# A change to a kernel

A Trainium2 kernel in Tile. Each change is traced through the code before it is run; then its result is given, and at the end why.

## The inputs

From the reference program:

~~~python
D_MODEL = 1024
BATCH = 1
SEQ = 1024
DEPTH = 2
RET_HEADS = 4
RET_HEAD_DIM = 128
RET_CHUNK = 128
DSA_HEADS = 8
DSA_HEAD_DIM = 64
DSA_PATTERNS = ((128, 1), (512, 4), (2048, 16))
DSA_BLOCK = 128
T5_BUCKETS = 32
T5_MAX_DIST = 2048
MLSTM_HEADS = 4
MLSTM_HEAD_DIM = 256
MLSTM_CHUNK = 128
MLSTM_CONV = 4
D_FF = 2816
FFN_CONV = 3
LN_EPS = 1e-5
DEEPNORM_ALPHA = (2.0 * DEPTH) ** 0.25
DEEPNORM_BETA = (8.0 * DEPTH) ** -0.25
N_EVEN = (DEPTH + 1) // 2
N_ODD = DEPTH // 2
RET_W = RET_HEADS * RET_HEAD_DIM
DSA_W = DSA_HEADS * DSA_HEAD_DIM
MIX_W_EVEN = RET_W + DSA_W
EVEN_IN = 4 * RET_W + 3 * DSA_W
EVEN_SPLITS = (RET_W, 2 * RET_W, 3 * RET_W, 4 * RET_W, 4 * RET_W + DSA_W, 4 * RET_W + 2 * DSA_W)
MLSTM_W = MLSTM_HEADS * MLSTM_HEAD_DIM
ODD_IN = 4 * MLSTM_W + 2 * MLSTM_HEADS
ODD_SPLITS = (2 * MLSTM_W, 3 * MLSTM_W, 4 * MLSTM_W)
kernel_name = "hybrid_retention_dilated_mlstm_deepnorm"
_drawn_inputs = setup_inputs
def setup_inputs(seed: int = 0) -> dict:
    key = jax.random.key(seed)
    ks = jax.random.split(key, 16)
    f32 = jnp.float32
    def nrm(k, shape, scale):
        return jax.random.normal(k, shape, f32) * scale
    d_in = D_MODEL ** -0.5
    x = nrm(ks[0], (BATCH, SEQ, D_MODEL), 1.0)
    even_scale = np.ones(EVEN_IN, np.float32)
    even_scale[2 * RET_W:3 * RET_W] = DEEPNORM_BETA
    even_scale[4 * RET_W + 2 * DSA_W:] = DEEPNORM_BETA
    even_w_in = nrm(ks[1], (N_EVEN, D_MODEL, EVEN_IN), d_in) * jnp.asarray(even_scale)
    even_w_out = nrm(ks[2], (N_EVEN, MIX_W_EVEN, D_MODEL), MIX_W_EVEN ** -0.5 * DEEPNORM_BETA)
    rel_bias = nrm(ks[3], (T5_BUCKETS, DSA_HEADS), 0.5)
    odd_scale = np.ones(ODD_IN, np.float32)
    odd_scale[2 * MLSTM_W:3 * MLSTM_W] = DEEPNORM_BETA
    odd_w_in = nrm(ks[4], (N_ODD, D_MODEL, ODD_IN), d_in) * jnp.asarray(odd_scale)
    i_bias = nrm(ks[5], (N_ODD, MLSTM_HEADS), 0.1)
    f_bias = jnp.linspace(3.0, 6.0, MLSTM_HEADS, dtype=f32) + nrm(ks[6], (N_ODD, MLSTM_HEADS), 0.1)
    odd_gate_b = jnp.concatenate([i_bias, f_bias], axis=-1)
    odd_conv_w = nrm(ks[7], (N_ODD, MLSTM_CONV, 2 * MLSTM_W), MLSTM_CONV ** -0.5)
    odd_w_out = nrm(ks[8], (N_ODD, MLSTM_W, D_MODEL), MLSTM_W ** -0.5 * DEEPNORM_BETA)
    ffn_w_up = nrm(ks[9], (DEPTH, D_MODEL, 2 * D_FF), d_in * DEEPNORM_BETA)
    ffn_conv_w = nrm(ks[10], (DEPTH, FFN_CONV, D_FF), FFN_CONV ** -0.5)
    ffn_conv_b = nrm(ks[11], (DEPTH, D_FF), 0.02)
    ffn_w_down = nrm(ks[12], (DEPTH, D_FF, D_MODEL), D_FF ** -0.5 * DEEPNORM_BETA)
    ln_g = 1.0 + nrm(ks[13], (DEPTH, 2, D_MODEL), 0.02)
    ln_b = nrm(ks[14], (DEPTH, 2, D_MODEL), 0.02)
    return {"x": x, "even_w_in": even_w_in, "even_w_out": even_w_out, "rel_bias": rel_bias, "odd_w_in": odd_w_in, "odd_gate_b": odd_gate_b, "odd_conv_w": odd_conv_w, "odd_w_out": odd_w_out, "ffn_w_up": ffn_w_up, "ffn_conv_w": ffn_conv_w, "ffn_conv_b": ffn_conv_b, "ffn_w_down": ffn_w_down, "ln_g": ln_g, "ln_b": ln_b}
def setup_inputs(seed=0):
    import zlib
    import numpy as np
    out = dict(_drawn_inputs(seed))
    spreads = {}
    factors = {'rel_bias': 7.818, 'odd_conv_w': 42.984, 'ffn_conv_b': 8.0, 'odd_w_out': 2.743}
    for name, (base, spread) in spreads.items():
        noise = np.random.default_rng([zlib.crc32(name.encode()), seed]).standard_normal(out[name].shape)
        drawn = base * np.exp(spread * noise) if base else spread * noise
        out[name] = __import__('jax').numpy.asarray(drawn.astype(out[name].dtype))
    for name, factor in factors.items():
        out[name] = (out[name] * factor).astype(out[name].dtype)
    return out
~~~

## The kernel

This version passes the check below. Parts that the changes do not touch are left out, as marked.

~~~python
import math
from contextlib import ExitStack, contextmanager
import numpy as np
import concourse.bass as bass
import concourse.tile as tile
from concourse import mybir
from concourse.masks import make_identity
F32 = mybir.dt.float32
F32R = mybir.dt.float32r
AF = mybir.ActivationFunctionType
ALU = mybir.AluOpType
PSUM = bass.MemoryType.PSUM
DRAM = bass.MemoryType.DRAM
P = 128
S = 1024
D = 1024
NT = S // P
KT = D // P
HALF = 512
# ... lines 20 to 24 left out
D_FF = 2816
NF = D_FF // P
# ... lines 27 to 30 left out
GROUPS = (3, 6)
# ... lines 32 to 34 left out
EVEN_FIRST = (4 * RET_HEADS + 8) * P
# ... lines 36 to 75 left out
class Trunk:
    def __init__(self, tc, ctx, cd):
# ... lines 78 to 80 left out
        self.opp = pool("opp", bufs=1)
        self.rawp = pool("rawp", bufs=4)
# ... lines 83 to 91 left out
        self.pending, self.ahead, self.sums = [], [], None
        self.new_operand()
    @contextmanager
    def psum(self, **pools):
        with ExitStack() as ctx:
# ... lines 97 to 101 left out
    def tile4(self, name):
        return self.xp.tile([P, S], F32, name=name, tag="xs")
    def raw(self, shape):
        n = math.prod(shape[1:])
        t = self.rawp.tile([P, RAW], F32, name="raw", tag="raw")[:, 0:n]
# ... lines 107 to 109 left out
    def split(self, raw, shape, tag, pool=None, sub=None, **kw):
# ... lines 111 to 141 left out
    def to_operand(self, xt, t, psum="wide"):
        nc = self.nc
        n = KT // 2 if psum == "narrow" else KT
        for k0 in range(0, KT, n):
# ... lines 146 to 154 left out
            if psum == "keep":
                self.kept[t] = c3(self.tile4("kept"))
                nc.scalar.copy(out=self.kept[t], in_=ps)
# ... lines 158 to 167 left out
    def rstd(self, var, n, eps=None):
        nc = self.nc
        ve = self.small.tile([P, n], F32, name="ve", tag=f"ve{n}")
        if eps is None:
# ... lines 172 to 187 left out
    def norm_step(self, xs, t, gb, dst, operand):
        nc = self.nc
        self.norm(xs[t], gb)
        nc.sync.dma_start(out=dst[t * P:(t + 1) * P, :], in_=xs[t])
        if operand and t >= LAG:
            self.to_operand(xs[t - LAG], t - LAG, operand)
        if operand and t == NT - 1:
            for i in range(NT - LAG, NT):
                self.pending.append(lambda i=i: self.to_operand(xs[i], i, operand))
        if operand == "keep" and t == NT - 1:
            self.pending += [lambda i=i: self.sums_of(i) for i in range(NT // 2)]
    def load_gb(self, pool, tag, g, b):
        out = []
        for ap in (g, b):
            t = pool.tile([P, D], F32, name="gb", tag=tag)
            self.nc.sync.dma_start(out=t, in_=ap.partition_broadcast(P))
            out.append(t)
        return out
    def put(self, h, t, ks, v, sub):
        hi, lo = (o[:, ks, t] for o in self.op[h])
        self.nc.scalar.copy(out=hi, in_=v)
        sub.tensor_sub(out=lo, in0=v, in1=hi)
    def put_reversed(self, h, k, v, sub):
        hi, lo = (c3(o[:, k, :]) for o in self.op[h])
        self.nc.scalar.copy(out=hi, in_=v)
        sub.tensor_sub(out=lo, in0=v, in1=hi)
    def out_weights(self, w_out, dh, place):
        nc, w = self.nc, []
        for k in range(0, KT, 2):
            raw = self.raw([P, 2, HALF])
            nc.sync.dma_start(out=raw, in_=w_out[k * P:(k + 2) * P, dh * HALF:(dh + 1) * HALF].rearrange("(k p) c -> p k c", p=P))
            for i in range(2):
                hi, lo = place(k + i)
                nc.scalar.copy(out=hi, in_=raw[:, i, :])
                nc.vector.tensor_sub(out=lo, in0=raw[:, i, :], in1=hi)
                w.append((hi, lo))
        return w
    def out_half(self, xs, t, w, dh):
        nc = self.nc
        dc = slice(dh * HALF, (dh + 1) * HALF)
        ps = self.pst("mix")
        xh, xl = (o[:, :, t % 4 * P:(t % 4 + 1) * P] for o in self.op[t // 4])
        for k in range(KT):
            hi, lo = w[k]
            nc.tensor.matmul(ps, lhsT=xh[:, k, :], rhs=hi, start=k == 0, stop=False)
            nc.tensor.matmul(ps, lhsT=xh[:, k, :], rhs=lo, start=False, stop=False)
            nc.tensor.matmul(ps, lhsT=xl[:, k, :], rhs=hi, start=False, stop=k == KT - 1)
        nc.vector.scalar_tensor_tensor(out=xs[t][:, dc], in0=xs[t][:, dc], scalar=ALPHA, in1=ps, op0=ALU.mult, op1=ALU.add)
    def out_first(self, w, x_dram, xs):
        for t in range(NT):
            xs.append(self.tile4("xs"))
            self.nc.sync.dma_start(out=xs[t], in_=x_dram[t * P:(t + 1) * P, :])
            self.out_half(xs, t, w, 0)
            yield
    def out_second(self, w_out, first, xs, gb_of, x_after):
        self.open_sums()
        with self.tc.tile_pool(name="outg", bufs=2) as gp:
            gb = self.load_gb(gp, "gb", *gb_of)
            a, b, _ = self.new_sums()
            w = self.out_weights(w_out, 1, lambda k: [x[:, k % 4, :] for x in (a, b)[k // 4]])
            drain(first)
            for t in range(NT):
                self.out_half(xs, t, w, 1)
                self.norm_step(xs, t, gb, x_after, "keep")
    def open_sums(self):
        self.sums, self.kept = ExitStack(), {}
        self.cp = self.sums.enter_context(self.tc.tile_pool(name="comb", bufs=1))
    def new_sums(self):
        return [tuple(self.cp.tile([P, 4, HALF], F32R, name=f"t{n}{i}", tag=f"t{n}{i}") for i in "hl") for n in (1, 2, 3)]
    def sums_of(self, t):
        nc = self.nc
        if t == 0:
            self.tp = self.sums.enter_context(self.tc.tile_pool(name="tmp", bufs=3))
            self.ts = self.new_sums()
        (b11, b21), (b12, b22) = ((x[:, 0:4, :], x[:, 4:8, :]) for x in (self.kept[t], self.kept[t + 4]))
        def difference(x, y, out=None):
            v = self.tp.tile([P, 4, P], F32, name="v", tag="s") if out is None else out
            nc.vector.tensor_sub(out=v, in0=x, in1=y)
            return v
        def put(n, v):
            hi, lo = (x[:, :, t * P:(t + 1) * P] for x in self.ts[n])
            nc.scalar.copy(out=hi, in_=v)
            nc.vector.tensor_sub(out=lo, in0=v, in1=hi)
        v = difference(b12, b11)
        put(0, v)
        u = difference(b22, v)
        put(1, u)
        put(2, difference(b22, b12))
        difference(b21, u, b22)
    def last_sums(self):
        b11, b21, b12, b22 = (self.quadrant(kh, th) for th in range(2) for kh in range(2))
        def last():
            for t in range(4):
                v = self.kept[t + 4][:, 4:8, :]
                hi, lo = (x[:, :, t * P:(t + 1) * P] for x in b12)
                self.nc.scalar.copy(out=hi, in_=v)
                self.nc.vector.tensor_sub(out=lo, in0=v, in1=hi)
        self.pending.append(last)
        return (b11, b21, b22, *self.ts, b12)
    def combine(self, cp, tp):
        nc = self.nc
        b11, b21, b12, b22 = (self.quadrant(kh, th) for th in range(2) for kh in range(2))
        new = lambda n: tuple(cp.tile([P, 4, HALF], F32R, name=f"{n}{i}") for i in "hl")
        t1, t2, t3 = new("t1"), new("t2"), new("t3")
        at = lambda o, i, k: o[i][:, k, :]
        def put(dst, k, v):
            nc.scalar.copy(out=at(dst, 0, k), in_=v)
            nc.vector.tensor_sub(out=at(dst, 1, k), in0=v, in1=at(dst, 0, k))
        def difference(a, b, k):
            v, e = (tp.tile([P, HALF], F32, name=n, tag="s") for n in "ve")
            nc.vector.tensor_sub(out=v, in0=at(a, 0, k), in1=at(b, 0, k))
            nc.vector.tensor_sub(out=e, in0=at(a, 1, k), in1=at(b, 1, k))
            nc.vector.tensor_add(out=v, in0=v, in1=e)
            return v
        for k in range(4):
            v = difference(b12, b11, k)
            put(t1, k, v)
            u = tp.tile([P, HALF], F32, name="u", tag="s")
            nc.vector.tensor_sub(out=u, in0=at(b22, 0, k), in1=v)
            nc.vector.tensor_add(out=u, in0=u, in1=at(b22, 1, k))
# ... lines 308 to 312 left out
        self.pending.append(rest)
        return b11, b21, b22, t1, t2, t3, b12
    def pair_raw(self, w, c0):
# ... lines 316 to 318 left out
        for b in range(2):
            raw = self.raw([P, 4, 2 * P])
            self.nc.sync.dma_start(out=raw, in_=w[4 * b * P:4 * (b + 1) * P, c0:c0 + 2 * P].rearrange("(k p) c -> p k c", p=P))
            raws.append(raw)
# ... lines 323 to 325 left out
    def pair_direct(self, w, c0, out, wide):
        nc = self.nc
        A = self.quads(self.pair_raw(w, c0))
        slabs = [[self.split(A[a][b], [P, 4, P], "w") for b in range(2)] for a in range(2)]
        for th in range(2):
            c = slice(th * HALF, (th + 1) * HALF)
            if wide:
                both = self.pj.tile([P, 2, HALF], F32, name="up", tag="pj")
            for a in range(2):
                ps = both[:, a, :] if wide else self.pst("up")
                for b in range(2):
                    self.product(ps, slabs[a][b], self.quadrant(b, th), b == 0, b == 1)
                nc.scalar.copy(out=out[a][:, c], in_=ps)
                self.flush(2 - a)
    def pair_tokens(self, w, c0, out):
        nc = self.nc
        parts = [self.split(raw[:, k:k + 2, :], [P, 2, 2 * P], "w", sub=nc.gpsimd if k else nc.vector) for raw in self.pair_raw(w, c0) for k in (0, 2)]
        for th in range(2):
            hi, lo = self.op[th]
            for t0 in (0, 2):
                ps = self.pst("up").rearrange("p (n c) -> p n c", n=2)
                for t in range(2):
                    for k in range(KT):
                        wh, wl = (x[:, k % 2, :] for x in parts[k // 2])
                        tt = slice((t0 + t) * P, (t0 + t + 1) * P)
                        nc.tensor.matmul(ps[:, t, :], lhsT=hi[:, k, tt], rhs=wh, start=k == 0, stop=False)
                        nc.tensor.matmul(ps[:, t, :], lhsT=hi[:, k, tt], rhs=wl, start=False, stop=False)
                        nc.tensor.matmul(ps[:, t, :], lhsT=lo[:, k, tt], rhs=wh, start=False, stop=k == KT - 1)
                for a in range(2):
                    nc.scalar.copy(out=c3(out[a])[:, 4 * th + t0:4 * th + t0 + 2, :], in_=ps[:, :, a * P:(a + 1) * P])
                self.flush(2 - t0 // 2)
    def pair_seven(self, w, c0, out, B, tp):
        nc = self.nc
        b11, b21, b22, t1, t2, t3, nt4 = B
        A = self.quads(self.pair_raw(w, c0))
        first, second = slice(0, HALF), slice(HALF, S)
        def total(op, n, x, y):
            t = tp.tile([P, 4, P], F32, name=n, tag="s")
            getattr(nc.vector, op)(out=t, in0=x, in1=y)
            return t
        def kept(n, ps):
            t = tp.tile([P, HALF], F32, name=n, tag="c")
            nc.scalar.copy(out=t, in_=ps)
            return t
        def times(x, y, ps=None):
            start = ps is None
            if start:
                ps = self.pst("up")
            self.product(ps, self.split(x, [P, 4, P], "w"), y, start, True, not start)
            return ps
        u = times(A[0][0], b11)
        m1 = kept("m1", u)
        nc.vector.tensor_add(out=out[0][:, first], in0=m1, in1=times(A[0][1], b21))
        s1 = total("tensor_add", "s1", A[1][0], A[1][1])
        s2 = total("tensor_sub", "s2", s1, A[0][0])
        times(s2, t2, u)
        u2 = kept("u2", u)
        v = times(s1, t1)
        m5 = kept("m5", v)
        times(total("tensor_sub", "s3", A[0][0], A[1][0]), t3, u)
        nc.vector.tensor_add(out=out[1][:, second], in0=m5, in1=u)
        times(total("tensor_sub", "s4", A[0][1], s2), b22, v)
        nc.vector.tensor_add(out=out[0][:, second], in0=u2, in1=v)
        self.flush()
        times(A[1][1], nt4, u)
        nc.scalar.copy(out=out[1][:, first], in_=u)
    def project_pairs(self, w, jobs, sink, aside=iter(()), tokens=False):
        new = lambda: [self.tile4("out") for _ in range(2)]
        next(aside, None)
        out = new()
        if self.sums:
            self.pair_direct(w, jobs[0], out, False)
            B = self.last_sums()
            sink(jobs[0] // P, out)
            with self.sums:
                for c0 in jobs[1:]:
                    out = new()
                    self.pair_seven(w, c0, out, B, self.tp)
                    sink(c0 // P, out)
                self.flush()
            self.sums = None
            return
        if tokens:
            self.pair_tokens(w, jobs[0], out)
        else:
            self.pair_direct(w, jobs[0], out, False)
        sink(jobs[0] // P, out)
        drain(aside)
        with self.tc.tile_pool(name="comb", bufs=1) as cp, self.tc.tile_pool(name="tmp", bufs=3) as tp:
            out = new()
            if tokens:
                self.pair_tokens(w, jobs[1], out)
            else:
                self.pair_direct(w, jobs[1], out, True)
            B = self.combine(cp, tp)
            sink(jobs[1] // P, out)
            for c0 in jobs[2:]:
                out = new()
                self.pair_seven(w, c0, out, B, tp)
                sink(c0 // P, out)
            self.flush()
    def ffn(self, layer, x_dram, w_up, par, w_down, gb_of, out):
        nc, tc = self.nc, self.tc
        col = lambda k, f: par[:, k * NF + f:k * NF + f + 1]
        act = self.act
        ts = {}
        def act_sums(j, o):
            (a11, a21), (a12, a22) = ([x[:, 0:HALF], x[:, HALF:]] for x in o)
            t = self.tp.tile([P, 4, HALF], F32, name="as", tag="as", bufs=1)
            nc.vector.tensor_add(out=t[:, 0, :], in0=a21, in1=a22)
            nc.vector.tensor_sub(out=t[:, 1, :], in0=t[:, 0, :], in1=a11)
            nc.vector.tensor_sub(out=t[:, 2, :], in0=a11, in1=a21)
            nc.vector.tensor_sub(out=t[:, 3, :], in0=a12, in1=t[:, 1, :])
            nc.sync.dma_start(out=self.act_sums[j], in_=t)
        def sink(f, o):
            for i in range(2):
                if f < NF:
                    t = ts[f + i] = self.tile4("t")
                    nc.scalar.activation(out=t, in_=o[i], func=AF.Identity, scale=col(2, f + i), bias=col(3, f + i))
                    for s in (1, 2):
                        nc.vector.scalar_tensor_tensor(out=t[:, s:], in0=o[i][:, :S - s], scalar=col(2 - s, f + i), in1=t[:, s:], op0=ALU.mult, op1=ALU.add)
                    nc.scalar.activation(out=t, in_=t, func=AF.Silu)
                else:
                    nc.vector.tensor_mul(out=o[i], in0=o[i], in1=ts.pop(f + i - NF))
                    nc.sync.dma_start(out=act[f + i - NF], in_=o[i])
            if NF <= f < NF + 2 * PAIRS:
                act_sums((f - NF) // 2, o)
        jobs = [g * D_FF + f * P for f in range(0, NF, 2) for g in range(2)]
        self.project_pairs(w_up, jobs, sink)
        self.ffn_down(layer, x_dram, w_down, gb_of, out)
    def ffn_down(self, layer, x_dram, w_down, gb_of, out):
        nc, tc = self.nc, self.tc
        act = self.act
        with tc.tile_pool(name="two", bufs=1) as ep, tc.tile_pool(name="sums", bufs=3) as tp, tc.tile_pool(name="gb", bufs=2) as gp:
            xs = []
            quads, kept, parts, a = {}, {}, {}, {}
            tags = ("", "op00", "op01", "op10", "op11", "two0", "two1", "op00", "op01")
            def load(j):
                rows = slice(2 * j, 2 * j + 2)
                if j == 0:
                    t = [self.raw([P, S]) for _ in range(4)]
                    for i in range(2):
                        nc.sync.dma_start(out=t[i], in_=act[2 * j + i])
                        nc.sync.dma_start(out=t[2 + i], in_=w_down[(2 * j + i) * P:(2 * j + i + 1) * P, :])
                else:
                    b = (ep if "two" in tags[j] else self.opp).tile([P, 4, S], F32, name="pair", tag=tags[j])
                    nc.sync.dma_start(out=b[:, 0:2, :], in_=act[rows].rearrange("f p s -> p f s"))
                    nc.sync.dma_start(out=b[:, 2:4, :], in_=w_down[2 * j * P:2 * (j + 1) * P, :].rearrange("(f p) d -> p f d", p=P))
                    t = [b[:, i, :] for i in range(4)]
                h = lambda x: [x[:, 0:HALF], x[:, HALF:]]
# ... lines 476 to 482 stand in the diff
                if j not in quads:
                    load(j)
                (a11, a21), (a12, a22), (b11, b12), (b21, b22) = quads[j]
                def difference(x, y, tag="s", **kw):
# ... lines 487 to 492 stand in the diff
                    x, y = a22, difference(b21, kept[j])
                elif i == 5:
                    x, y = a.pop((i, j)), difference(b12, b11)
                    kept[j] = difference(b22, y, tag="t2", bufs=max(GROUPS))
                elif i == 6:
                    x, y = a.pop((i, j)), kept[j]
                else:
                    x, y = a.pop((i, j)), b22 if i == 3 else difference(b22, b12)
                parts[i, j] = [self.split(v, [P, HALF], "w") for v in (x, y)]
            def add(row, c, t, v, first=False):
                dst = xs[4 * row + t][:, c * HALF:(c + 1) * HALF]
                if first:
                    nc.vector.scalar_tensor_tensor(out=dst, in0=dst, scalar=ALPHA, in1=v, op0=ALU.mult, op1=ALU.add)
                else:
                    nc.vector.tensor_add(out=dst, in0=dst, in1=v)
            chains = {1: ("u", 0, 0), 5: ("v", 1, 1), 6: ("u", 0, 1), 3: ("v", 0, 1), 7: ("u", 1, 1), 2: ("w", 0, 0), 4: ("u", 1, 0)}
            groups = [range(sum(GROUPS[:n]), sum(GROUPS[:n + 1])) for n in range(len(GROUPS))]
            steps = [(groups[0], i, j) for j in groups[0] for i in (1, 5)]
# ... lines 511 to 519 stand in the diff
            for _, i, j in steps[:ahead]:
                prepare(i, j)
            banks = {}
            for n, (g, i, j) in enumerate(steps):
                if n + LEAD < len(steps):
# ... lines 525 to 533 stand in the diff
                if begin:
                    if (chain == "u") == (g is groups[0]):
                        banks[chain] = [v[:, m, :] for v in [self.pj.tile([P, 2, HALF], F32, name="dn", tag="pj") for _ in range(2)] for m in range(2)]
                    else:
                        banks[chain] = [self.pst("dn") for _ in range(4)]
                (ah, al), (bh, bl) = parts.pop((i, j))
                for t in range(4):
                    tt = slice(t * P, (t + 1) * P)
                    ps = banks[chain][t]
                    nc.tensor.matmul(ps, lhsT=ah[:, tt], rhs=bh, start=begin, stop=False, skip_group_check=more)
                    nc.tensor.matmul(ps, lhsT=ah[:, tt], rhs=bl, start=False, stop=False, skip_group_check=more)
                    nc.tensor.matmul(ps, lhsT=al[:, tt], rhs=bh, start=False, stop=j == g[-1], skip_group_check=more)
                if j == g[-1]:
                    done = {(0, 0): 1, (1, 1): 5, (0, 1): 6, (1, 0): 4}
                    for t in range(4):
                        add(row, c, t, banks[chain][t], g is groups[0] and done[row, c] == i)
                    if i in (4, 3, 2):
                        del banks[chain]
            acts = {}
            def operand(h):
                a = ep.tile([P, NF - 2 * PAIRS, 2, HALF], F32R, name="act", tag=f"two{h}")
                for n in range(0, NF - 2 * PAIRS, 2):
                    raw = self.raw([P, 2, HALF])
                    f = 2 * PAIRS + n
                    nc.sync.dma_start(out=raw, in_=act[f:f + 2, :, h * HALF:(h + 1) * HALF].rearrange("f p s -> p f s"))
                    for i in range(2):
                        nc.scalar.copy(out=a[:, n + i, 0, :], in_=raw[:, i, :])
                        nc.vector.tensor_sub(out=a[:, n + i, 1, :], in0=raw[:, i, :], in1=a[:, n + i, 0, :])
                        acts[h, n + i] = a[:, n + i]
            downs = {}
            def weights(h):
                for n in range(0, NF - 2 * PAIRS, 2):
                    raw = self.raw([P, 2, HALF])
                    r0 = (2 * PAIRS + n) * P
                    nc.sync.dma_start(out=raw, in_=w_down[r0:r0 + 2 * P, h * HALF:(h + 1) * HALF].rearrange("(f p) d -> p f d", p=P))
                    for i in range(2):
                        downs[h, n + i] = self.split(raw[:, i, :], [P, HALF], "w")
            weights(0)
            operand(0)
            weights(1)
            operand(1)
            if layer + 1 < DEPTH:
                self.new_operand()
            for t in range(NT):
                tt = slice(t % 4 * P, (t % 4 + 1) * P)
                for dh in range(2):
                    ps = self.pst("dn")
                    last = NF - 2 * PAIRS - 1
                    for n in range(last + 1):
                        a, (wh, wl) = acts[t // 4, n], downs[dh, n]
                        nc.tensor.matmul(ps, lhsT=a[:, 0, tt], rhs=wh, start=n == 0, stop=False)
                        nc.tensor.matmul(ps, lhsT=a[:, 0, tt], rhs=wl, start=False, stop=False)
                        nc.tensor.matmul(ps, lhsT=a[:, 1, tt], rhs=wh, start=False, stop=n == last)
                    add(t // 4, dh, t % 4, ps)
                self.norm_step(xs, t, gb, out, "narrow" if layer + 1 < DEPTH else None)
    def bias_rows(self, rel_bias, t_onehot, t_nlog, vd):
        nc = self.nc
        with self.tc.tile_pool(name="bias0", bufs=1) as bp:
# ... lines 592 to 598 left out
            for c0 in range(0, VLEN, HALF):
                n = min(HALF, VLEN - c0)
                ps = self.pst("bias")
                nc.tensor.matmul(ps[0:DSA_HEADS, 0:n], lhsT=rb, rhs=oh[:, c0:c0 + n], start=True, stop=True)
                nc.vector.scalar_tensor_tensor(out=nl[:, c0:c0 + n], in0=ps[0:DSA_HEADS, 0:n], scalar=-1.0, in1=nl[:, c0:c0 + n], op0=ALU.mult, op1=ALU.add)
            nc.scalar.dma_start(out=vd, in_=nl)
    def to_tokens(self, src, dst, view=None):
        nc = self.nc
        def later():
# ... lines 608 to 612 left out
            nc.scalar.dma_start(out=dst, in_=src if view is None else view)
        self.pending.append(later)
    def even_mixer(self, w_in, rel_bias, t_onehot, t_nlog, t_rot, t_ret, w_out, x_dram, gb_of, x_after):
# ... lines 616 to 619 left out
        h.update({n: self.dram.tile([NT // 2, P, RET_HEADS, 2 * P], F32, name=n) for n in ("qr", "kr", "vr", "gr")})
        half = self.dram.tile([S, D], F32, name="half")
        kinds = ("qr", "kr", "vr", "gr", "qd", "kd", "vd")
        rot, loaded = [], {}
        def sink(f, o):
            kind, i0 = kinds[f // 4], f % 4
            if f * P == jobs[-2]:
                self.dsa_load(h, loaded, 0)
            if kind in ("qr", "kr") and not rot:
                for i in range(2):
                    rot.append(self.tile4("rot"))
                    nc.sync.dma_start(out=rot[i], in_=t_rot[i])
            for i, x in enumerate(o):
                if kind in ("qd", "kd"):
                    hi, lo = (self.xp.tile([P, S], F32R, name=n, tag="xs") for n in ("dh", "dl"))
                    if kind == "qd":
                        x = c3(x)[:, :, ::-1]
                        nc.scalar.mul(out=c3(hi), in_=x, mul=-0.125)
                        nc.vector.scalar_tensor_tensor(out=c3(lo), in0=x, scalar=-0.125, in1=c3(hi), op0=ALU.mult, op1=ALU.subtract)
                    else:
                        nc.scalar.copy(out=hi, in_=x)
                        nc.gpsimd.tensor_sub(out=lo, in0=x, in1=hi)
                    for n, t in enumerate((hi, lo)):
                        nc.sync.dma_start(out=h[kind][i0 + i][n], in_=t.bitcast(F32))
                    continue
                if kind == "vd":
                    nc.sync.dma_start(out=h[kind][i0 + i], in_=x)
                    continue
                if kind == "gr":
                    nc.scalar.activation(out=x, in_=x, func=AF.Silu)
                elif kind in ("qr", "kr"):
                    sw = self.tile4("sw")
                    nc.scalar.copy(out=sw[0:64, :], in_=x[64:P, :])
                    nc.scalar.copy(out=sw[64:P, :], in_=x[0:64, :])
                    nc.vector.tensor_mul(out=x, in0=x, in1=rot[0])
                    nc.gpsimd.tensor_mul(out=sw, in0=sw, in1=rot[1])
                    nc.gpsimd.tensor_add(out=x, in0=x, in1=sw)
                dst = h[kind].rearrange("n p h c -> h p n c")[i0 + i]
                src = x.rearrange("p (n c) -> p n c", n=NT // 2)
                if kind == "vr":
                    self.to_tokens(x, dst, src)
                else:
                    (nc.sync if kind != "gr" else nc.scalar).dma_start(out=dst, in_=src)
        at = lambda kind, i: (4 * kinds.index(kind) + i) * P
        jobs = [EVEN_FIRST, at("vd", 2), at("kd", 0), at("qd", 0), at("vr", 0), at("vr", 2), at("kr", 0), at("kr", 2),
                at("qr", 0), at("qr", 2), at("kd", 2), at("qd", 2), at("gr", 0), at("gr", 2)]
        with tc.tile_pool(name="queries", bufs=1) as self.qp:
            rows = self.bias_rows(rel_bias, t_onehot, t_nlog, vd)
            next(rows)
            self.pending.append(lambda: drain(rows))
            self.project_pairs(w_in, jobs, sink, tokens=True)
            xs = []
            with tc.tile_pool(name="dsa", bufs=1) as dp, tc.tile_pool(name="ret", bufs=1) as rp:
                mix = self.even_out(w_out, x_dram, half, xs)
                self.dsa_heads(dp, vd, h, loaded, self.retention(rp, t_ret, h), mix)
        self.open_sums()
        with tc.tile_pool(name="outg", bufs=2) as gp:
            gb = self.load_gb(gp, "gb", *gb_of)
            for t in range(NT):
                if t >= NT // 2:
                    next(mix)
                self.norm_step(xs, t, gb, x_after, "keep")
    def even_out(self, w_out, x_dram, half, xs):
        nc = self.nc
        def weights(ks):
            w = {}
            for k in ks:
                raw = self.tile4("raw")
                nc.sync.dma_start(out=raw, in_=w_out[k * P:(k + 1) * P, :])
                for dh in range(2):
                    w[k, dh] = self.split(raw[:, dh * HALF:(dh + 1) * HALF], [P, HALF], "w")
            return w
        def unit(x, t, dh, w, ks, alpha):
            dc = slice(dh * HALF, (dh + 1) * HALF)
            ps = self.pst("mix")
            xh, xl = (o[:, :, t % 4 * P:(t % 4 + 1) * P] for o in self.op[t // 4])
            for k in ks:
                hi, lo = w[k, dh]
                nc.tensor.matmul(ps, lhsT=xh[:, k, :], rhs=hi, start=k == ks[0], stop=False)
                nc.tensor.matmul(ps, lhsT=xh[:, k, :], rhs=lo, start=False, stop=False)
                nc.tensor.matmul(ps, lhsT=xl[:, k, :], rhs=hi, start=False, stop=k == ks[-1])
            if alpha:
                nc.vector.scalar_tensor_tensor(out=x[:, dc], in0=x[:, dc], scalar=ALPHA, in1=ps, op0=ALU.mult, op1=ALU.add)
            else:
                nc.vector.tensor_add(out=x[:, dc], in0=x[:, dc], in1=ps)
        first, second = range(KT // 2), range(KT // 2, KT)
        w = weights(first)
        yield
        for t in range(NT):
            rows = slice(t * P, (t + 1) * P)
            x = self.tile4("xs")
            nc.sync.dma_start(out=x, in_=x_dram[rows, :])
            for dh in range(2):
                unit(x, t, dh, w, first, True)
                if dh:
                    nc.sync.dma_start(out=half[rows, :], in_=x)
                yield
        w = weights(second)
        yield
        for t in range(NT):
            xs.append(self.tile4("xs"))
            nc.sync.dma_start(out=xs[t], in_=half[t * P:(t + 1) * P, :])
            for dh in range(2):
                unit(xs[t], t, dh, w, second, False)
            yield
    def dsa_load(self, h, loaded, pair, parts=("k", "q0", "q1", "v")):
        nc = self.nc
        got = loaded.setdefault(pair, {})
        for n in parts:
            if n == "k":
                for i, c in enumerate("hl"):
                    got["k" + c] = self.xp.tile([P, S], F32R, name="k" + c, tag="xs")
                    nc.sync.dma_start(out=got["k" + c].bitcast(F32), in_=h["kd"][pair][i])
            elif n == "v":
                got["v"] = self.tile4("v")
# ... lines 735 to 740 left out
    def dsa_heads(self, dp, vd, h, loaded, ret, mix):
# ... lines 742 to 750 left out
        def logits(pair, i):
# ... lines 752 to 757 left out
            for c0 in range(0, n, HALF):
                m = min(HALF, n - c0)
                wide = max(2 * P, m)
                both = self.pj.tile([P, 2, HALF], F32, name="s", tag="pj")
                for j, (q, k) in enumerate(parts):
                    for hh, hp in enumerate(heads):
                        nc.tensor.matmul(both[:, hh, 0:wide], lhsT=got[q, i // 4][hp, ic], rhs=got[k][hp, c0:c0 + wide], start=j == 0, stop=j == 2)
                for hh in range(2):
                    mn = self.small.tile([P, 1], F32, name="mn", tag="mn", bufs=6)
                    nc.vector.tensor_tensor_reduce(
                        out=ps[hh][:, c0:c0 + m], in0=both[:, hh, 0:m], in1=bias[pair, hh][:, S - n + c0:S - n + c0 + m], op0=ALU.add, op1=ALU.min,
                        scale=1.0, scalar=3.0e38, accum_out=mn)
                    mins[hh].append(mn)
# ... lines 771 to 829 left out
    def retention(self, rp, t_ret, h):
# ... lines 831 to 839 left out
        def load(m):
            tiles = []
            for name in ("kr", "qr", "vr", "gr"):
                t = self.raw([P, S])
                nc.sync.dma_start(out=t.rearrange("p (h c) -> p h c", h=RET_HEADS), in_=h[name][m])
                tiles.append(t.rearrange("p (h n c) -> p h n c", h=RET_HEADS, n=2))
            for n in range(2):
                srcs[2 * m + n] = [t[:, :, n, :] for t in tiles]
        def normal():
            while last:
# ... lines 850 to 852 left out
                normed.append((n, g, ys))
# ... lines 854 to 863 left out
        for n in range(NT):
            if n % 2 == 0:
                load(n // 2)
# ... lines 867 to 904 left out
            last.append((n, g, ys, mv, self.rstd(mv[:, :, 1], 4, eps)))
# ... lines 906 to 909 left out
    def odd_gates(self, w_in, gate_b, gt, aold, mxd):
# ... lines 911 to 913 left out
        with self.tc.tile_pool(name="gates", bufs=7) as gp:
            raw = self.raw([P, KT, P])
            nc.gpsimd.memset(raw, 0.0)
            for r0, c0 in ((0, g0), (32, g0 + H)):
                nc.sync.dma_start(out=raw[:, :, r0:r0 + H], in_=w_in[:, c0:c0 + H].rearrange("(k p) c -> p k c", p=P))
# ... lines 919 to 973 left out
    def odd_mixer(self, w_in, gate_b, par, w_out, x_dram, gb_of, x_after):
# ... lines 975 to 981 left out
        def sink(f, o):
            kind = kinds[f // 8]
            for i, v in enumerate(o):
                dst = h[kind][f % 8 + i]
                if kind == "vm" and f // 2 % 4 < 2:
                    nc.scalar.dma_start(out=dst, in_=v)
                    continue
                if kind == "vm":
                    self.to_tokens(v, dst)
                    continue
                if kind == "om":
                    nc.scalar.activation(out=v, in_=v, func=AF.Sigmoid)
                else:
                    t = self.tile4("qk")
                    self.conv_silu(v, t, par, f + i, 16, 4)
                    v = t
                nc.scalar.dma_start(out=dst, in_=v)
        at = lambda kind, i: (8 * kinds.index(kind) + 2 * i) * P
        jobs = [at("vm", 0), at("vm", 1)]
        jobs += [at(kind, i) for i in range(H) for kind in ("vm", "km", "qm")[i < 2:]]
        jobs += [at("om", i) for i in range(H)]
        self.project_pairs(w_in, jobs, sink, self.odd_gates(w_in, gate_b, gt, aold, mxd), True)
        w = self.out_weights(w_out, 0, lambda k: [self.wp.tile([P, HALF], F32R, name="w", tag=f"w{i}") for i in "hl"])
        xs = []
        first = self.out_first(w, x_dram, xs)
        with tc.tile_pool(name="ml", bufs=1) as mp:
            self.ml_heads(mp, h, gt, aold, mxd, first)
        self.out_second(w_out, first, xs, gb_of, x_after)
    def ml_heads(self, mp, h, gt, aold, mxd, first):
        nc = self.nc
        H, W = ML_HEADS, ML_DIM + 2
# ... lines 1013 to 1023 left out
        def load(n):
            c = slice(n * P, (n + 1) * P)
            E = early[:, n] if n < 2 else mp.tile([P, H, P], F32, name="E", tag="E", bufs=2)
            nc.sync.dma_start(out=E, in_=mxd[:, c].partition_broadcast(P))
            k, q, og = self.tile4("k"), self.tile4("q"), self.raw([P, S])
            v = self.raw([P, H, W])
            chunk = lambda name: h[name].rearrange("s p t -> p s t")[:, :, c]
            nc.sync.dma_start(out=c3(k), in_=chunk("km"))
            nc.sync.dma_start(out=c3(q), in_=chunk("qm"))
            for i in heads:
                nc.sync.dma_start(out=c3(v[:, i, 0:ML_DIM]), in_=chunk("vm")[:, 2 * i:2 * i + 2, :])
            nc.sync.dma_start(out=c3(og), in_=chunk("om"))
            nc.gpsimd.memset(v[:, :, ML_DIM:], 1.0)
            srcs[n] = E, k, q, v, og
# ... lines 1038 to 1059 left out
        def rest(n):
# ... lines 1061 to 1063 left out
            for i in heads:
# ... lines 1065 to 1075 left out
                if n < NT - 1:
                    old = states[i]
                    new = states[i] = old or mp.tile([P, 2, W], F32, name="state", tag=f"state{i}")
                    for d in range(2):
                        kv = self.pst("kvm")[:, 0:W]
                        product(kv, [slab(x, 2 * i + d) for x in kt], [x[:, i, :] for x in v])
                        if n == 0:
                            nc.vector.tensor_copy(out=new[:, d, :], in_=kv)
                        else:
                            nc.vector.scalar_tensor_tensor(out=new[:, d, :], in0=old[:, d, :], scalar=aold[:, i, n:n + 1], in1=kv, op0=ALU.mult, op1=ALU.add)
# ... lines 1086 to 1101 left out
        load(0)
        load(1)
        score(0)
        last = None
        for n in range(NT):
# ... lines 1107 to 1109 left out
            if n + 2 < NT:
                load(n + 2)
# ... lines 1112 to 1118 left out
def build(tc, a, cd):
    nc = tc.nc
    with ExitStack() as ctx:
# ... lines 1122 to 1136 left out
        with m.psum(pj=2, sm=4):
            xt = [m.tile4("x0") for _ in range(NT)]
            for t in range(NT):
# ... lines 1140 to 1142 left out
                if t == NT // 2 - 1:
                    m.ahead.append(m.pair_raw(a["even_w_in"][0], EVEN_FIRST))
            for t in range(NT // 2):
                m.to_operand(xt[t], t)
            for t in range(NT // 2, NT):
                m.pending.append(lambda t=t: m.to_operand(xt[t], t))
            m.pending.append(tables)
# ... lines 1150 to 1170 left out
~~~

## The check

Each version is built for the chip and then run in the instruction-level simulator with its race detector on. The run must end, and the outputs must be finite and agree with the reference within bounds. A version can fail by a data race, a semaphore race, a deadlock, NaN or inf, wrong values, a read of memory that it has not written, or a refusal by the build. The simulator fills memory that was never written with NaN and refuses most reads of bytes that still belong to an earlier tile. Tile gives a tile its slot at its first write; tiles of one tag take their slots in the order in which the code first writes them, while other ready work may be reordered; a deadlock over slots is found when the kernel is built. The race detector takes semaphore waits and drains, with what follows from them, as order. Queue order serves between TensorE's matmuls and transposes, except in the row-tile case below; on another engine it does not order a compute instruction's write after an earlier compute instruction's read, whatever the distance. It also counts as data races, when nothing orders them, two engines on one PSUM bank and 32-partition quadrant, reads included; two matmuls from different row tiles of one tiling mode into one bank and quadrant; and two Pool instructions in which different Q7 cores both read or both write the same 16 partitions, the cores being counted from each operand's start partition. A wait on an engine's compute instruction covers its earlier compute instructions. Most reads of SBUF or PSUM bytes last written under another tensor's name are refused, padding included.

## Change 1, to the kernel above

~~~diff
--- before.py
+++ after.py
@@ -476,7 +476,7 @@
                 quads[j] = [h(x) for x in t]
             def fetch(i, j):
                 n = {5: 0, 6: 1, 7: 2, 3: 3}.get(i)
-                if n is not None:
+                if n is not None and (i != 5 or j not in groups[0]):
                     a[i, j] = tp.tile([P, HALF], F32, name="a", tag="a", bufs=6)
                     nc.sync.dma_start(out=a[i, j], in_=self.act_sums[j][:, n, :])
             def prepare(i, j):
@@ -487,6 +487,9 @@
                     t = tp.tile([P, HALF], F32, name="t", tag=tag, **kw)
                     nc.vector.tensor_sub(out=t, in0=x, in1=y)
                     return t
+                if i == 5 and j in groups[0]:
+                    a[i, j] = tp.tile([P, HALF], F32, name="a", tag="s")
+                    nc.vector.tensor_add(out=a[i, j], in0=a21, in1=a22)
                 if i in (1, 2):
                     x, y = ((a11, b11), (a12, b21))[i - 1]
                 elif i == 4:
@@ -511,9 +514,6 @@
             steps += [(g, i, j) for g in groups for i in chains for j in g if g is not groups[0] or i not in (1, 5)]
             for j in groups[0]:
                 load(j)
-            for t in range(NT):
-                xs.append(self.tile4("xs"))
-                nc.sync.dma_start(out=xs[t], in_=x_dram[t * P:(t + 1) * P, :])
             ahead = 2
             for _, i, j in steps[:LEAD]:
                 fetch(i, j)
@@ -525,9 +525,14 @@
                     fetch(*steps[n + LEAD][1:])
                 if n + ahead < len(steps):
                     prepare(*steps[n + ahead][1:])
-                if n in (2, 5, 8, 11):
-                    load(3 + n // 3)
-                if n == 14:
+                if n in (1, 3):
+                    for t in range(4):
+                        xs.append(self.tile4("xs"))
+                        r = len(xs) * P
+                        nc.sync.dma_start(out=xs[-1], in_=x_dram[r - P:r, :])
+                if n in (4, 7, 10, 13):
+                    load(2 + n // 3)
+                if n == 16:
                     gb = self.load_gb(gp, "gb", *gb_of)
                 chain, row, c = chains[i]
                 begin, more = chain not in banks, i in (6, 3, 7, 4)
~~~

### Trace

1. The hunks, in order.
   - Hunk 1: `fetch` skips the `act_sums` DMA when `i == 5` and `j` is in `groups[0]`. Tag "a" (bufs=6) of pool `sums` gets three fewer tiles.
   - Hunk 2: `prepare` builds that operand as `a21 + a22` on VectorE, in a `[P, HALF]` fp32 tile of tag "s" (bufs=3 by pool default).
   - Hunk 3: the eight `xs` tiles and their `x_dram` loads leave the prologue.
   - Hunk 4: they return inside the loop, four at n=1 and four at n=3, with rows taken from `len(xs)`. The loads of pairs 3 to 6 move from n = 2, 5, 8, 11 to n = 4, 7, 10, 13. The gb load moves from n=14 to n=16.

2. Step list. `GROUPS = (3, 6)` gives groups 0..2 and 3..8. The steps are n=0 (1,0), n=1 (5,0), n=2 (1,1), n=3 (5,1), n=4 (1,2), n=5 (5,2). Then come i=6 at n=6..8, i=3 at 9..11, i=7 at 12..14, i=2 at 15..17 and i=4 at 18..20. Group 1 runs from n=21 to n=62.

3. Does every popped key of `a` exist? For (5,0), (5,1) and (5,2) `fetch` makes none. `prepare` assigns `a[i, j]` before the `elif i == 5` branch runs `a.pop((i, j))`. For (5,3)..(5,8) the fetch condition is `j not in groups[0]`, hence true, and the prepare condition is false, so the DMA path supplies the tile. For i = 6, 7, 3 the clause `i != 5` keeps the fetch. The two conditions are exact complements for i=5. `a` is only subscripted in `prepare`, so it stays the enclosing dictionary, and it is rebound as a name only after the loop. Every key is made exactly once.

4. Is the new value the old one? Column 0 of the stored sums was `tensor_add(out=t[:, 0, :], in0=a21, in1=a22)` with `(a11, a21), (a12, a22)` the halves of `o[0]` and `o[1]`. The same `o[i]`, after the multiply, goes to `act[f + i - NF]`. `load(j)` reads `act[2j]` and `act[2j + 1]`, and `h` splits each at HALF, so a21 is tokens 512..1023 of file 2j and a22 the same of file 2j+1. The operands and the fp32 add are the same. The value matches.

5. Who writes a21 and a22 first? `for j in groups[0]: load(j)` precedes the first `prepare`. Pair 0 lies in four raw tiles, pairs 1 and 2 in op00 and op01, filled by DMA. The add reads these tiles by their own names, so Tile's dependency covers the DMA. The operands are SBUF fp32 over 128 partitions, legal for VectorE, and both start at partition 0. Column 0 of `act_sums[0..2]` is now unread, which breaks nothing.

6. Can the source tiles be recycled before the new read? Pair 0's raw tiles serve until prepare(4,0), at n=16, and the next `self.raw` call is in `weights(0)` after the loop. op00 is retaken by pair 7, whose `load` comes from prepare(1,7), step 25, at n=23. Its last pair-1 reader is prepare(4,1), step 19, at n=17. The new readers, steps 1, 3 and 5, are earlier still.

7. Tag "s": can the new tile starve it? In prepare(5,j) the writes are `a`, then y = b12 - b11: two live tiles against three slots. `kept[j]` uses tag "t2". Both are read by the two splits at the end of the same `prepare`. Take (5,0), (5,1), (5,2) in that order: first writes a0, y0, a1, y1, a2, y2. a1 takes slot 3, y1 takes the slot of a0, a2 that of y0, and y2 that of a1. Every one waits for splits written in an earlier prepare, never in the same one. Those splits may wait for "w" slots, which earlier matmuls free. The matmul's bank, where it must wait, waits on reads earlier still. Every edge points backward in program order, so no cycle forms. Later tag-"s" tiles (prepare 7, prepare 4 and group 1's prepare 5, one each) begin after these. The number of slots and their size are unchanged, so space does not grow.

8. Tag "a": does leaving three tiles out disturb the rotation? `LEAD` is on a line left out. Outstanding fetches lie between the prepared step and step n+LEAD. Removing steps 1, 3 and 5 lowers that count early, and the later sequence 6, 3, 7, then group 1, is the same list. Fetch order still equals pop order. No new wait appears.

9. Are the `xs` tiles there when `add` indexes them? The first add comes when `j == g[-1]`, j=2. At n=4, i=1, row 0 uses `xs[0..3]`, appended at n=1. At n=5, i=5, row 1 uses `xs[4..7]`, appended at n=3. The load branch stands before the add in the loop body, and no index runs past the list. Row numbers: after the first append r=128, giving `x_dram[0:128]`. The fourth gives 384:512, the fifth 512:640 and the eighth 896:1024. These equal the old rows.

10. Does moving them reorder tag "xs"? Within `ffn_down` no printed line before the loop or inside it calls `tile4` otherwise, and `project_pairs` ended with its flush. The earlier holders, `out` and `ts`, are read by vector work and DMAs issued before. So the first writes of the eight tiles wait only on older readers. The sync queue may hold back fetches behind those DMAs, but what it waits for does not depend on them. Each `dst` is then scaled by the `first` adds: (0,0) at i=1, (1,1) at i=5, (0,1) at i=6, (1,0) at i=4. That flag logic is untouched, and the DMA-to-VectorE wait is Tile's.

11. The pair loads: n=4 gives 2+1=3, n=7 gives 4, n=10 gives 5, n=13 gives 6. Each occurs once. The first need is prepare(1,3), step 21, at n=19, then pairs 4, 5, 6 at n=20, 21, 22. All four are in `quads` by then, so the fallback `load` does not duplicate them. Pairs 7 and 8 take the fallback as before. The sum tiles for steps 21 onward still come by `fetch`.

12. Tags op10, op11, two0 and two1 are first written in the same order. `operand(0)` and `operand(1)` take two0 and two1 after the loop, behind the last readers of pairs 5 and 6. gb is loaded at n=16 of 63 steps, and its only use, `norm_step`, follows the loop, so the name is bound. The new `t` and `r` names in the loop body are not read later before being set; `for t in range(4)` resets `t`.

13. PSUM: no matmul, bank choice or start flag changes. The added VectorE instruction touches SBUF only, so no bank × quadrant pairing is added to those the Trainium skill's page "PSUM — Partial Sum Buffer" warns of. Its neighbour, the split's `tensor_sub`, reads what VectorE wrote before it (`a`, and y from `difference`): a read after writing on one engine. The skill's VectorE page warns that queue order does not make such a read safe. Here both accesses name tracked tiles, so Tile sets the wait.

14. Weighing: no fault was met. The riskiest new access is the tag-"s" operand for step (5,j), which shares three slots with y. It closes because both are consumed by `parts[i, j] = [self.split(v, [P, HALF], "w") for v in (x, y)]` in the same call. The next risk, `xs[4..7]` at n=5, closes by `if n in (1, 3)`. The forecast is that the version builds, runs and agrees with the reference.

Verdict before the run: it passes the check (chance of passing: 95 in 100).

### Result

The version passed the check. It also gave the right result on a Trainium2 chip.

## Why change 1 passed

A near version deadlocked:

~~~text
DeadlockException: Deadlock detected!
Tile pair_9794 (needed by I-9795, InstDMACopy from kernel.py::475) is waiting for a slot of tag 'op00' of pool 'opp' (bufs=1); all of that tag's slots are held by pair_9180.
Tile pair_9819 (needed by I-9820, InstDMACopy from kernel.py::475) is waiting for a slot of tag 'op01' of pool 'opp' (bufs=1); all of that tag's slots are held by pair_9183.
Tile a_9300 (needed by I-9301, InstTensorTensor from kernel.py::495) is waiting for a slot of tag 'a' (without tag= or offset=, a tile's tag is its name) of pool 'sums' (bufs=6); all of that tag's slots are held by a_9186, a_9188, a_9212, a_9236, a_9276, a_9298.
[cut]
~~~

From that version to this one:

~~~diff
--- before.py
+++ after.py
@@ -241,5 +241,5 @@
             yield
     def out_second(self, w_out, first, xs, gb_of, x_after):
-        self.open_sums(1)
+        self.open_sums()
         with self.tc.tile_pool(name="outg", bufs=2) as gp:
             gb = self.load_gb(gp, "gb", *gb_of)
@@ -250,6 +250,6 @@
                 self.out_half(xs, t, w, 1)
                 self.norm_step(xs, t, gb, x_after, "keep")
-    def open_sums(self, direct):
-        self.sums, self.kept, self.direct = ExitStack(), {}, direct
+    def open_sums(self):
+        self.sums, self.kept = ExitStack(), {}
         self.cp = self.sums.enter_context(self.tc.tile_pool(name="comb", bufs=1))
     def new_sums(self):
@@ -395,12 +395,9 @@
         out = new()
         if self.sums:
-            for n in range(self.direct):
-                out = out if n == 0 else new()
-                self.pair_direct(w, jobs[n], out, n > 0)
-                if n == self.direct - 1:
-                    B = self.last_sums()
-                sink(jobs[n] // P, out)
+            self.pair_direct(w, jobs[0], out, False)
+            B = self.last_sums()
+            sink(jobs[0] // P, out)
             with self.sums:
-                for c0 in jobs[self.direct:]:
+                for c0 in jobs[1:]:
                     out = new()
                     self.pair_seven(w, c0, out, B, self.tp)
@@ -492,5 +489,5 @@
                     return t
                 if i == 5 and j in groups[0]:
-                    a[i, j] = tp.tile([P, HALF], F32, name="a", tag="a", bufs=6)
+                    a[i, j] = tp.tile([P, HALF], F32, name="a", tag="s")
                     nc.vector.tensor_add(out=a[i, j], in0=a21, in1=a22)
                 if i in (1, 2):
@@ -681,5 +678,5 @@
                 mix = self.even_out(w_out, x_dram, half, xs)
                 self.dsa_heads(dp, vd, h, loaded, self.retention(rp, t_ret, h), mix)
-        self.open_sums(2)
+        self.open_sums()
         with tc.tile_pool(name="outg", bufs=2) as gp:
             gb = self.load_gb(gp, "gb", *gb_of)
~~~

The change could most easily have broken at the slot of the computed operand. In the passing version it is `tp.tile([P, HALF], F32, name="a", tag="s")`. That tag has three slots and is written only inside `prepare`, so its order of first writes is its order of use. Its first six tiles are a0, y0, a1, y1, a2, y2. The fourth waits only for a0, whose reader is the split of an earlier `prepare`, so every wait points backward.

The near version wrote `tag="a", bufs=6`. `fetch` fills that tag `LEAD` steps ahead, while `prepare` runs two ahead. The message has `a_9300`, needed by an InstTensorTensor, waiting while six "a" tiles hold every slot. `a_9298` and its instruction come just before it, which fits a fetch followed by `prepare` in one trip. Only the three operands (5,0), (5,1) and (5,2) are computed into this tag, so at most two of the six holders are computed. At least four were fetched for steps of i=6 and later chains, whose splits come later in the code. They wait behind this operand for the "w" slots and the chain, while it waits for them. The op00 and op01 lines likely follow from that stall, since pairs 1 and 2 are still to be read. The other lines that differ, those of `open_sums` and `project_pairs`, write no tile of pool `sums`.

The deciding rule, that tiles of one tag are first written in code order, is the check's; the six holders are from the message.

The trace in hindsight. Step 7 decided it: it laid out the tag-"s" writes and found each wait pointing to an earlier `prepare`. Its slot sequence recounts correctly, and y has one more reader, `kept[j] = difference(b22, y, ...)`, in the same call. Step 8 rested on `LEAD`, which stands on a line left out; it found that fetch order equals pop order, but did not say that putting the new tile in tag "a" would break exactly that. The build and run settle the doubts over slots, the order of the `xs` loads and the moved pair loads; the separate chip run gave the right result.

To carry over. When an operand that was prefetched by DMA is computed at its point of use instead, check whether its tag is also filled further ahead for later steps; tiles first written before it that wait behind it must not hold every slot.
